# A change to a kernel

A Trainium2 kernel in raw Bass. Each change is traced through the code before it is run; then its result is given, and at the end why.

## The inputs

From the reference program:

~~~python
D_MODEL = 1024
BATCH = 1
SEQ = 1024
DEPTH = 1
DEC_BATCH = 8
DEC_SEQ = 16
PAST_LEN = 512
CHUNK = 64
HEAD_DIM = 64
N_HEADS = D_MODEL // HEAD_DIM
H_B = (5 * N_HEADS) // 16
H_C = (5 * N_HEADS) // 16
H_A = N_HEADS - H_B - H_C
D_MIX = N_HEADS * HEAD_DIM
D_IN = 3 * D_MIX + H_A
BAND_CHUNKS = 8
BAND = BAND_CHUNKS * CHUNK
REL_CLIP = 128
N_REL = 2 * REL_CLIP + 1
Q_BLOCK = 128
N_GROUPS = 4
EXPERTS_PER_GROUP = 4
N_EXPERTS = N_GROUPS * EXPERTS_PER_GROUP
TOP_K = 2
D_EXPERT = D_MODEL // 4
D_PLE = 256
FORGET_BIAS = 2.0
EPS = 1e-6
ATTN_SCALE = HEAD_DIM ** -0.5
NEG_INF = -1e30
kernel_name = 'streaming_hybrid_fox_band_stickbreak_hmoe'
~~~

The reference program's inputs, by name, type and shape:

~~~text
x_prompt: float32 [1, 1024, 1024]
x_sample: float32 [8, 16, 1024]
p_prompt: float32 [1, 1, 1024, 256]
p_sample: float32 [1, 8, 16, 256]
cache_a_k: float32 [1, 8, 512, 6, 64]
cache_a_v: float32 [1, 8, 512, 6, 64]
cache_a_logf: float32 [1, 8, 512, 6]
cache_b_k: float32 [1, 8, 512, 5, 64]
cache_b_v: float32 [1, 8, 512, 5, 64]
cache_c_k: float32 [1, 8, 512, 5, 64]
cache_c_v: float32 [1, 8, 512, 5, 64]
norm_mix: float32 [1, 1024]
w_in: float32 [1, 1024, 3078]
b_f: float32 [1, 6]
g_qa: float32 [1, 64]
g_ka: float32 [1, 64]
g_qb: float32 [1, 64]
g_kb: float32 [1, 64]
rel_bias: float32 [1, 5, 257]
g_mix_out: float32 [1, 1024]
w_out: float32 [1, 1024, 1024]
norm_ffn: float32 [1, 1024]
w_router_group: float32 [1, 1024, 4]
b_router_group: float32 [1, 4]
w_router_expert: float32 [1, 1024, 16]
b_router_expert: float32 [1, 16]
w_exp_gate: float32 [1, 16, 1024, 256]
w_exp_up: float32 [1, 16, 1024, 256]
w_exp_down: float32 [1, 16, 256, 1024]
w_ple: float32 [1, 256, 1024]
norm_ple: float32 [1, 1024]
w_ple_gate: float32 [1, 1024, 1024]
~~~

## The kernel

This version passes the check below. Parts that the changes do not touch are left out, as marked.

~~~python
from contextlib import ExitStack
import concourse.bass as bass
from concourse import mybir
F32 = mybir.dt.float32
F32R = mybir.dt.float32r
BF16 = mybir.dt.bfloat16
ACT = mybir.ActivationFunctionType
ALU = mybir.AluOpType
AX = mybir.AxisListType
ds = bass.ds
P = 128
D = 1024
KD = D // P
# ... lines 14 to 17 left out
NT = TOK // P
# ... lines 19 to 22 left out
DIN = 3 * D + HA
# ... lines 24 to 39 left out
def wait(e, sem, count, own=None):
    if isinstance(count, int) and count <= 0:
        return
    e.wait_ge(sem, count)
    if own is not None and not isinstance(count, int):
        e.sem_inc(own, 1)
class Steps:
    def __init__(self, e, sem, base, own=None):
        self.e, self.sem, self.base, self.n, self.own = e, sem, base, 0, own
# ... lines 49 to 65 left out
def constants(sb):
    c = {}
    c["ident"] = sb("ident", [P, P], F32)
# ... lines 69 to 82 left out
def fill_matrices(pool, c, s):
# ... lines 84 to 92 left out
    for name, v in (("ident", 0.0), ("identb", 0.0), ("ones", 1.0), ("keep_stick", 1.0), ("causal", 0.0),
                    ("causal_s", 0.0), ("same_s", 0.0), ("stick", 0.0), ("stick_s", 0.0)):
        s.then(pool.memset(c[name][:, :], v))
    for name in ("ident", "identb"):
# ... lines 97 to 107 left out
    s.then(pool.tensor_tensor(rows[:, 0:2], rows[:, 0:2], rows[:, 2:4], ALU.add))
    s.then(pool.tensor_tensor(c["parity"][:, 0:1], rows[:, 0:1], rows[:, 1:2], ALU.add))
    s.then(pool.tensor_scalar(c["parity"][:, 1:2], c["parity"][:, 0:1], -1.0, 1.0, ALU.mult, ALU.add))
# ... lines 111 to 117 left out
def projection(nc, c, a, dram, h, early):
    with ExitStack() as ctx:
        sb = lambda n, s, d=F32: ctx.enter_context(nc.sbuf_tensor(n, s, d))
        ps = lambda n, s: ctx.enter_context(nc.psum_tensor(n, s, F32))
        used = []
        def sem(n):
            used.append(ctx.enter_context(nc.semaphore(n)))
            return used[-1]
        two = range(2)
        W = 512
        NGRP = 6
        NU = NGRP * NT
# ... lines 130 to 132 left out
        ZS, XS, QS = 4, 3, 4
        w_raw = h[:, 0:4, :].rearrange("p g n -> p (g n)").rearrange("p (k n) -> p k n", k=KD)
        w_high = [early["w_high"], sb("w_high1", [P, KD, W], F32R)]
        w_low = [early["w_low"], sb("w_low1", [P, KD, W], F32R)]
# ... lines 137 to 144 left out
        xr = h[:, 4 + XS:NT, :]
        cs = xr[0:HA * NB].rearrange("p u d -> p (u d)")[:, 0:2 * (PAST + TS)].rearrange("p (i n) -> p i n", i=2)
        sqx = sb("sqx", [P, D], BF16)
# ... lines 148 to 216 left out
        units = [(g, n) for g in range(NGRP) for n in range(NT)]
# ... lines 218 to 223 left out
        with nc.Block() as block:
            @block.sync
            def _(sp):
# ... lines 227 to 233 left out
                def load_rows(n):
                    wait(sp, rows_scaled, n - 1)
                    sp.dma_start(xr[:, n % 2, :], a["x"][n * P:n * P + P, :]).then_inc(r_loaded[n % 2], 16)
# ... lines 237 to 244 left out
                for i, src in enumerate(("g_ka", "g_kb")):
                    sp.dma_start(gk[:, i, :], a[src].partition_broadcast(P)).then_inc(small_loaded, 16)
                for i, src in enumerate(("g_qa", "g_qb")):
# ... lines 248 to 251 left out
                sp.dma_start(f_raw[:, :, :], a["w_in"].rearrange("(k p) n -> p k n", p=P)[:, :, 3 * D:DIN]).then_inc(f_loaded, 16)
# ... lines 253 to 267 left out
                for U, (g, n) in enumerate(units):
# ... lines 269 to 321 left out
            def _(pool):
# ... lines 323 to 327 left out
                pool.sem_inc(matrices_made, 1)
# ... lines 329 to 334 left out
                pool.tensor_scalar(biasx[:, 0:EXT - REL], biasx[:, 0:EXT - REL], biasx[:, EXT - REL:EXT - REL + 1], None, ALU.add)\
                    .then_inc(bias_ready, 1)
            @block.tensor
            def _(pe):
                def group(U):
# ... lines 340 to 343 left out
                    for k in range(KD):
# ... lines 345 to 348 left out
                        for i, (xs, ws) in enumerate(((x_high, w_low), (x_low, w_high), (x_high, w_high))):
                            mm = pe.matmul(zp[:, U % 3, :], xs[:, k, n * P:n * P + P], ws[g % 2][:, k, :],
                                           start=(k == 0 and i == 0), stop=(k == KD - 1 and i == 2))
                    mm.then_inc(group_done, 1)
                def turn(U):
                    pe.wait_ge(z_ready, U + 1)
                    wait(pe, turned_taken, U - 1)
                    for j in range(4):
                        mm = pe.transpose(tp[:, U % 2, P * j:P * j + P], z[:, U % ZS, P * j:P * j + P], c["ident"][:, :])
                    mm.then_inc(turned, 1)
                for U, (g, n) in enumerate(units):
# ... lines 360 to 364 left out
                    if U == unit(0, 8):
                        pe.wait_ge(f_lower, 1)
                        for i, (lo, w) in enumerate(((0, W), (W, W), (2 * W, P))):
# ... lines 368 to 372 left out
                    if U == unit(1, 1):
                        pe.wait_ge(f_copied, 1)
                        for m in range(NT):
                            mm = pe.transpose(fp[:, 0, 2 * HA * m:2 * HA * m + 2 * HA], fT[:, P * m:P * m + P],
                                              c["ident"][0:2 * HA, 0:2 * HA])
                        mm.then_inc(f_turned, 1)
                    if U == unit(1, 4):
                        pe.wait_ge(logf_ready, 1)
                        for m in range(NT):
                            mm = pe.transpose(fp[0:HA, m // 4, P * (m % 4):P * (m % 4) + P], logf[:, m, :], c["ident"][:, :])
                        mm.then_inc(lf_turned, 1)
            @block.scalar
            def _(act):
# ... lines 386 to 390 left out
                def split_weights(g, k):
                    act.wait_ge(w_loaded[k // 2], 16 * (g + 1))
                    wait(act, group_done, NT * (g - 1))
                    act.activation(w_high[g % 2][:, k, :], w_raw[:, k, :], ACT.Copy, scale=gmix[:, k:k + 1]).then_inc(w_upper, 1)
                row_steps = Steps(act, row_chain, 0)
                def rows(n):
                    act.wait_ge(r_loaded[n % 2], 16 * (n // 2 + 1))
                    row_steps.then(act.activation(sqx[:, :], xr[:, n % 2, :], ACT.Square, accum_out=ssx[:, 0, n:n + 1]))
                    row_steps.then(act.activation(ssx[:, 1, n:n + 1], ssx[:, 0, n:n + 1], ACT.Ln, bias=c["eps"][:, :], scale=1.0 / D))
                    act.activation(ssx[:, 0, n:n + 1], ssx[:, 1, n:n + 1], ACT.Exp, scale=-0.5).then_inc(rows_scaled, 1)
                def split_x(n, ks=slice(0, KD)):
                    if n == 0 and ks.start == 0:
                        act.wait_ge(x_first, 16)
                    else:
                        act.wait_ge(x_loaded[n % XS], 16 * (n // XS + 1))
                    act.activation(x_high[:, ks, n * P:n * P + P], stage[n % XS][:, ks, :], ACT.Copy).then_inc(x_upper, 1)
                head_steps = Steps(act, head_chain, 0)
                def take(U):
                    g, n = units[U]
                    if g == 0:
                        act.wait_ge(rows_scaled, n + 1)
                    if U >= ZS:
                        if turns(U - ZS):
                            act.wait_ge(turned, U - ZS + 1)
                        wait(act, z_stored[U % ZS], 16 * stores_before(U))
                    act.wait_ge(group_done, U + 1)
                    act.activation(z[:, U % ZS, :], zp[:, U % 3, :], ACT.Copy, scale=ssx[:, 0, n:n + 1]).then_inc(group_taken, 1)
                def scales(U):
                    g, n = units[U]
                    if turns(U):
                        nh = NORMED[g % 2]
                        act.wait_ge(squares_ready, U + 1)
                        head_steps.then(act.activation(hss[:, 1, 0:nh], hss[:, 0, 0:nh], ACT.Ln, bias=c["eps"][:, :], scale=1.0 / HD))
                        act.activation(hss[:, 1, 0:nh], hss[:, 1, 0:nh], ACT.Exp, scale=-0.5).then_inc(heads_scaled, 1)
                for j in range(KD // 2):
                    load_weights(0, j)
                act.wait_ge(made, 3)
                split_x(0, slice(0, KH))
                act.wait_ge(gmix_loaded, 16)
                split_weights(0, 0)
                split_weights(0, 1)
                split_x(0, slice(KH, KD))
                for k in range(2, KD):
                    split_weights(0, k)
                split_x(1)
                rows(0)
                for j in range(KD // 2):
                    load_weights(1, j)
                for U, (g, n) in enumerate(units):
# ... lines 440 to 449 stand in the diff
                        act.activation(f_split[:, :, 0:HA], f_raw[:, :, :], ACT.Copy).then_inc(f_upper, 1)
                    if g > 0 and g + 1 < NGRP and n == 0:
                        load_weights(g + 1, 3)
                    if g + 2 < NGRP and n in (4, 6, 8):
                        load_weights(g + 2, n // 2 - 2)
                    if U == unit(1, 2):
                        log_steps = Steps(act, log_chain, 0)
                        t = lambda i: lft[:, i].rearrange("p n h -> p (n h)")
                        act.wait_ge(gates_in, 1)
                        log_steps.then(act.activation(t(1), t(0), ACT.Abs))
                        log_steps.then(act.activation(t(1), t(1), ACT.Exp, scale=-1.0))
                        act.activation(t(2), t(1), ACT.Ln, bias=c["one"][:, :]).then_inc(gates_log, 1)
            @block.vector
            def _(dve):
                def lower_x(n, ks=slice(0, KD)):
                    dve.wait_ge(x_upper, n + 2 if ks.stop == KD else 1)
                    dve.tensor_tensor(x_low[:, ks, n * P:n * P + P], stage[n % XS][:, ks, :],
                                      x_high[:, ks, n * P:n * P + P].bitcast(F32), ALU.subtract).then_inc(x_lower, 1)
                def lower_weights(g, k):
                    dve.wait_ge(w_upper, KD * g + k + 1)
                    dve.scalar_tensor_tensor(out=w_low[g % 2][:, k, :], in0=w_raw[:, k, :], scalar=gmix[:, k:k + 1],
                                             in1=w_high[g % 2][:, k, :].bitcast(F32), op0=ALU.mult, op1=ALU.subtract)\
                       .then_inc(w_lower, 1)
                norm_steps = Steps(dve, norm_chain, 0)
                def normalise(U):
                    g, n = units[U]
                    nh = NORMED[g % 2]
                    row = z[:, U % ZS, :]
                    dve.wait_ge(group_taken, U + 1)
                    wait(dve, heads_scaled, U)
                    norm_steps.then(dve.tensor_tensor(sq[:, 0:HD * nh], row[:, 0:HD * nh], row[:, 0:HD * nh], ALU.mult))
                    dve.tensor_reduce(hss[:, 0, 0:nh], sq[:, 0:HD * nh].rearrange("p (h d) -> p h d", d=HD), AX.X, ALU.add)\
                       .then_inc(squares_ready, 1)
                def scale_heads(U):
                    g, n = units[U]
                    nh = NORMED[g % 2]
                    row = z[:, U % ZS, :]
                    dve.wait_ge(heads_scaled, U + 1)
                    heads = row[:, 0:HD * nh].rearrange("p (h d) -> p h d", d=HD)
                    scaled = dve.tensor_tensor(heads, heads, hss[:, 1, 0:nh].unsqueeze(2).to_broadcast([P, nh, HD]), ALU.mult)
                    if g < 2:
                        scaled.then_inc(z_ready, 1)
                        return
                    norm_steps.then(scaled)
                    na = HA if g % 2 == 0 else 0
                    for i, (lo, hi) in enumerate(((0, na), (na, nh))):
                        if lo < hi:
                            part = row[:, HD * lo:HD * hi].rearrange("p (h d) -> p h d", d=HD)
                            ins = dve.tensor_tensor(part, part, gk[:, i, :].unsqueeze(1).to_broadcast([P, hi - lo, HD]), ALU.mult)
# ... lines 499 to 525 left out
                for U, (g, n) in enumerate(units):
# ... lines 527 to 532 left out
                    if g + 1 < NGRP and n > 0:
# ... lines 534 to 540 left out
                    if U == unit(1, 0):
                        dve.wait_ge(f_done, 1)
                        for i, (lo, w) in enumerate(((0, W), (W, W), (2 * W, P))):
                            ins = dve.tensor_copy(fT[:, lo:lo + w], fp[0:2 * HA, i, 0:w])
                        ins.then_inc(f_copied, 1)
                    if U == unit(1, 1):
# ... lines 547 to 549 left out
                        gate_steps.then(dve.tensor_tensor(lft[:, 0], both[:, :, 1, :], lft[:, 0], ALU.add))
                        gate_steps.then(dve.tensor_tensor(lft[:, 0], lft[:, 0], ssx[:, 0, :].unsqueeze(2).to_broadcast([P, NT, HA]),
                                                          ALU.mult))
                        dve.tensor_tensor(lft[:, 0], lft[:, 0], bf[:, :].unsqueeze(1).to_broadcast([P, NT, HA]), ALU.add)\
# ... lines 554 to 558 left out
                    if U == unit(1, 5):
                        dve.wait_ge(lf_turned, 1)
                        for i, (lo, w) in enumerate(((0, W), (W, W), (2 * W, P))):
                            ins = dve.tensor_copy(lfT[:, lo:lo + w], fp[0:HA, i, 0:w])
                        ins.then_inc(lf_ready, 1)
                    if U == unit(2, 1):
# ... lines 565 to 567 left out
                        sum_steps.then(dve.tensor_tensor_scan(cp[:, 0, :], ones, lfT[:, 0:SEQ], 0.0, ALU.mult, ALU.add))
                        dve.tensor_scalar(cp[:, 1, :], cp[:, 0, :], -1.0, None, ALU.mult).then_inc(sums_ready, 1)
                    if U == unit(2, 4):
# ... lines 571 to 574 left out
                        sum_steps.then(dve.tensor_tensor_scan(cs[:, 0, :], ones, lc[:, :], 0.0, ALU.mult, ALU.add))
# ... lines 576 to 589 left out
    for half in range(2):
# ... lines 591 to 603 left out
def heads(nc, c, a, dram, merged, released, early, late, mixw):
    name = "heads_"
    with ExitStack() as ctx:
        sb = lambda n, s, d=F32: ctx.enter_context(nc.sbuf_tensor(name + n, s, d))
        ps = lambda n, s: ctx.enter_context(nc.psum_tensor(name + n, s, F32))
        def sem(n):
            released.append(ctx.enter_context(nc.semaphore(name + n)))
            return released[-1]
        two = range(2)
# ... lines 613 to 641 left out
        for g, (h0, nh) in enumerate(pairs):
# ... lines 643 to 665 left out
        by_dve = [soft(U) and (G - piece0[U]) % 2 == 1 for G, (U, _) in enumerate(pieces)]
# ... lines 667 to 702 left out
        with nc.Block() as block:
            @block.sync
            def _(sp):
                def load_tokens(g):
# ... lines 707 to 729 left out
                    if g == 1:
                        for s, count_ in enumerate(early["rows_stored"]):
# ... lines 732 to 765 left out
            def _(pool):
                pool.memset(qm[0], 0.0)
                pool.memset(qm[1], 0.0).then_inc(ready, 1)
                for g, (h0, nh) in enumerate(pairs):
# ... lines 770 to 776 left out
            def _(pe):
                ident, identb = c["ident"], c["identb"]
# ... lines 779 to 822 left out
                def back(U):
                    if prompt(U):
                        pe.wait_ge(moved, prompts[U] + 1)
                        pe.transpose(op[:, U % 2, P:2 * P], oT[:, U % 2, :], ident[:, :]).then_inc(backed, 1)
                def turn(U):
                    for G in range(piece0[U], piece0[U + 1]):
# ... lines 829 to 831 left out
                        for x, (e, b) in enumerate(blocks[U][i:i + 4]):
# ... lines 833 to 836 left out
                            mm = pe.transpose(tp[:, G % 2, P * x:P * x + P], prob[:, U % RING, e, P * b:P * b + P], ident[:, :])
                        mm.then_inc(turned, 1)
                def values(U):
# ... lines 840 to 847 left out
                    at = {b: x for x, b in enumerate(blocks[U])}
# ... lines 849 to 929 left out
            def _(dve):
                def add_bias(U, e):
# ... lines 932 to 948 left out
                    dve.tensor_tensor_reduce(out=prob[:, U % RING, e, 0:w], in0=src, in1=off, scale=-1.0, scalar=-NEG,
                                             op0=ALU.add, op1=ALU.min, accum_out=least[:, U % 4, e:e + 1]).then_inc(biased, 1)
                def scan(U, e):
# ... lines 952 to 954 left out
                    dve.tensor_tensor_scan(down, down, c["zero"][:, :].to_broadcast([P, n]), 1.0, ALU.mult, ALU.add)\
# ... lines 956 to 974 left out
                def write(U):
# ... lines 976 to 982 left out
                    if not prompt(U):
# ... lines 984 to 993 left out
                        dve.tensor_tensor(out(QT), first_half[:, 0:nh, :], second_half[:, 0:nh, :], ALU.add).then_inc(written, 1)
# ... lines 995 to 1035 left out
    return (n + 1, 0, m + 1) if u else (n + 1, 1, m)
def over_tile_steps(e, step):
    step(0, 0, 0)
    step(1, 1, 0)
    with e.Fori(1, NT // 2) as m:
        step(2 * m, 0, m)
        step(2 * m + 1, 1, m)
    step(NT - 1, 0, NT // 2)
    step(NT, 1, NT // 2)
def among(x):
    return not isinstance(x, int) or 0 <= x < NT
def mixing(nc, c, a, dram, merged, h, logits, released, mixw, x_stored, wg_raw, g_ple, counts, gate_loaded):
    with ExitStack() as ctx:
        sb = lambda n, s, d=F32: ctx.enter_context(nc.sbuf_tensor("mix_" + n, s, d))
        ps = lambda n, s: ctx.enter_context(nc.psum_tensor("mix_" + n, s, F32))
        sem = lambda n: ctx.enter_context(nc.semaphore("mix_" + n))
        two = range(2)
        w_out, w_low, w_r, b_r, gmo, gff, gcol = (mixw[n] for n in ("w_out", "w_low", "w_r", "b_r", "gmo", "gff", "gcol"))
        w_high = [sb(f"w_high{i}", [P, KD, 512], F32R) for i in two]
        xr = sb("xr", [P, 2, D])
        xn = sb("xn", [P, 2, D])
        m2 = sb("m2", [P, D])
        mT = [sb(f"mT{u}", [P, KD, P], F32R) for u in two]
        mT_low = [sb(f"mT_low{u}", [P, KD, P], F32R) for u in two]
        hT = sb("hT", [P, KD, P])
        sq = mixw["spare"][:, 0:D]
        sm = sb("sm", [P, 2, 3])
        sh = sb("sh", [P, 2])
        zeros = mixw["spare"][0:ROWS, D:D + D // 4]
        tm = ps("tm", [P, 2, 512])
        tx = ps("tx", [P, 2, 512])
        om = ps("om", [P, 2, 512])
        lg = ps("lg", [P, 512])
        x_loaded = [sem(f"x_loaded{u}") for u in two]
        act_chain = sem("act_chain")
        row_chain = sem("row_chain")
        w_scaled = sem("w_scaled")
        m_scale = sem("m_scale")
        m_normed = sem("m_normed")
        m_turned = sem("m_turned")
        m_copied = sem("m_copied")
        m_lowered = sem("m_lowered")
        w_split = sem("w_split")
        w_lowered = sem("w_lowered")
        mixed = sem("mixed")
        h_ready = sem("h_ready")
        h_scale = sem("h_scale")
        h_turned = sem("h_turned")
        h_copied = sem("h_copied")
# ... lines 1085 to 1090 stand in the diff
        zeroed = sem("zeroed")
        with nc.Block() as block:
            @block.sync
            def _(sp):
                def load(n):
                    wait(sp, h_ready, n - 1)
                    sp.dma_start(xr[:, n % 2, :], a["x"][n * P:n * P + P, :]).then_inc(x_loaded[n % 2], 16)
                load(0)
                load(1)
                gv = a["w_ple_gate"].rearrange("(k p) n -> p k n", p=P)
                sp.dma_start(g_ple[:, :], a["norm_ple_cols"]).then_inc(gate_loaded, 16)
                for n in range(NT):
                    if n + 2 < NT:
                        load(n + 2)
                    if n in (2, 4):
                        i = n // 2 - 1
                        sp.dma_start(wg_raw[i], gv[:, :, 512 * i:512 * i + 512]).then_inc(gate_loaded, 16)
                    sp.wait_ge(x_normed, n + 1)
                    sp.dma_start(dram["x_rows"][n * P:n * P + P, :], xn[:, n % 2, :]).then_inc(x_stored[n % 2], 16)
            @block.tensor
            def _(pe):
                def turn(src, dst, ready, copied, n, done):
                    pe.wait_ge(ready, n + 1)
                    for half in two:
                        wait(pe, copied, 2 * (n - 1) + half + 1)
                        for j in range(4 * half, 4 * half + 4):
                            mm = pe.transpose(dst[:, half, P * (j % 4):P * (j % 4) + P], src(j), c["ident"][:, :])
                        mm.then_inc(done, 1)
                def turn_merged(n):
# ... lines 1120 to 1154 stand in the diff
                    s = Steps(act, act_chain, 6 * n)
                    u = n % 2
                    wait(act, m_normed, n - 1)
                    for g, (h0, nh) in enumerate(GROUPS):
                        s.then(act.activation(sq[:, 0:HD * nh], merged[:, n, HD * h0:HD * (h0 + nh)], ACT.Square,
                                              accum_out=sm[:, u, g:g + 1]))
                    s.then(act.activation(sm[:, u, 0:1], sm[:, u, 0:1], ACT.Ln, bias=c["eps"][:, :], scale=1.0 / (HD * HA)))
                    s.then(act.activation(sm[:, u, 1:3], sm[:, u, 1:3], ACT.Ln, bias=c["eps"][:, :], scale=1.0 / (HD * HB)))
                    s.then(act.activation(sm[:, u, :], sm[:, u, :], ACT.Exp, scale=-0.5))
                    act.sem_inc(m_scale, 1)
# ... lines 1165 to 1171 stand in the diff
                    s.then(act.activation(sh[:, u:u + 1], sh[:, u:u + 1], ACT.Ln, bias=c["eps"][:, :], scale=1.0 / D))
                    act.activation(sh[:, u:u + 1], sh[:, u:u + 1], ACT.Exp, scale=-0.5).then_inc(h_scale, 1)
                def copies(src, dst, turned, free, count, n, done):
                    for half in two:
                        act.wait_ge(turned, 2 * n + half + 1)
                        wait(act, free, count)
                        act.activation(dst[:, 4 * half:4 * half + 4, :].rearrange("p j n -> p (j n)"), src[:, half, :],
                                       ACT.Copy).then_inc(done, 1)
                def split(i):
                    for k in range(KD):
                        act.activation(w_high[i][:, k, :], w_out[i][:, k, :], ACT.Copy).then_inc(w_split, 1)
                group_scale(0)
                split(0)
                copies(tm, mT[0], m_turned, mixed, 0, 0, m_copied)
                split(1)
                for n in range(NT + 1):
                    if n > 0:
                        row_scale(n - 1)
                    if n + 1 < NT:
                        group_scale(n + 1)
                    if 0 < n < NT:
                        copies(tx, hT, h_turned, routed, n - 1, n - 1, h_copied)
                    if n + 1 < NT:
                        copies(tm, mT[(n + 1) % 2], m_turned, mixed, n, n + 1, m_copied)
            @block.vector
            def _(dve):
                def norm_heads(n):
                    dve.wait_ge(m_scale, n + 1)
                    wait(dve, m_turned, 2 * n)
                    for g, (h0, nh) in enumerate(GROUPS):
                        cols = slice(HD * h0, HD * (h0 + nh))
                        ins = dve.scalar_tensor_tensor(out=m2[:, cols], in0=merged[:, n, cols], scalar=sm[:, n % 2, g:g + 1],
                                                       in1=gmo[:, cols], op0=ALU.mult, op1=ALU.mult)
                    ins.then_inc(m_normed, 1)
                def norm_rows(n):
                    dve.wait_ge(h_scale, n + 1)
                    wait(dve, x_stored[n % 2], 16 * (n // 2))
                    dve.scalar_tensor_tensor(out=xn[:, n % 2, :], in0=h[:, n, :], scalar=sh[:, n % 2:n % 2 + 1], in1=gff[:, :],
# ... lines 1210 to 1224 stand in the diff
                    dve.scalar_tensor_tensor(out=logits[:, n, :], in0=lg[:, 0:NG + NE], scalar=sh[:, n % 2:n % 2 + 1], in1=b_r[:, :],
                                             op0=ALU.mult, op1=ALU.add).then_inc(logits_ready, 1)
                def lower_weights(i):
                    for k in range(KD):
                        dve.wait_ge(w_split, KD * i + k + 1)
                        dve.tensor_tensor(w_low[i][:, k, :], w_out[i][:, k, :], w_high[i][:, k, :].bitcast(F32), ALU.subtract)\
                           .then_inc(w_lowered, 1)
                def lower(n):
                    for half in two:
                        dve.wait_ge(m_copied, 2 * n + half + 1)
                        wait(dve, mixed, n - 1)
                        hi = mT[n % 2][:, 4 * half:4 * half + 4, :].rearrange("p j n -> p (j n)")
                        lo = mT_low[n % 2][:, 4 * half:4 * half + 4, :].rearrange("p j n -> p (j n)")
                        dve.tensor_tensor(lo, tm[:, half, :], hi.bitcast(F32), ALU.subtract).then_inc(m_lowered, 1)
                norm_heads(0)
                lower_weights(0)
                lower(0)
                lower_weights(1)
# ... lines 1243 to 1250 stand in the diff
                        norm_heads(n + 1)
                    if n < NT:
# ... lines 1253 to 1259 stand in the diff
                pool.iota(counts_i["desc"][:, :], pattern=[[-1, 4]], base=4, channel_multiplier=0)
                pool.iota(counts_i["step"][:, :], pattern=[[BS, NT]], base=0, channel_multiplier=0)
                pool.iota(counts_i["block"][:, :], pattern=[[1, 2 * SLOTBLOCKS]], base=0, channel_multiplier=0)
                pool.iota(counts_i["row"][:, :], pattern=[[1, ROWS]], base=0, channel_multiplier=0)
                pool.iota(counts_i["tile"][:, :], pattern=[[1, NT]], base=0, channel_multiplier=0)
                pool.iota(counts_i["lane"][:, :], pattern=[[0, 1]], base=0, channel_multiplier=1).then_inc(iotas, 1)
                pool.wait_ge(iotas, 1)
                for n in counts_i:
                    pool.tensor_copy(counts[n][:, :], counts_i[n][:, :])
                pool.memset(counts["ones"][:, :], 1.0)
                pool.memset(counts["root"][:, :], -0.5)
                pool.memset(zeros[:, :], 0.0).then_inc(zero_made, 1)
                pool.wait_ge(zero_made, 1)
                spread = zeros[:, :].unsqueeze(1).to_broadcast([ROWS, 4, D // 4])
                for j in range(4 * LEAST_PAIRS, 4 * PAIRS):
                    pool.dma_start(dram["grouped"][j * ROWS:(j + 1) * ROWS, :].rearrange("p (i n) -> p i n", i=4), spread)\
                        .then_inc(zeroed, 16)
                for s in released:
                    pool.sem_clear(s)
                pool.wait_ge(zeroed, 16 * 4 * (PAIRS - LEAST_PAIRS))
def moe(nc, c, a, dram, h, logits, gates, slots, owner, x_stored, wg_raw, wg, g_ple, counts, gate_loaded):
    with ExitStack() as ctx:
        sb = lambda n, s, d=F32: ctx.enter_context(nc.sbuf_tensor("moe_" + n, s, d))
        ps = lambda n, s: ctx.enter_context(nc.psum_tensor("moe_" + n, s, F32))
        sem = lambda n: ctx.enter_context(nc.semaphore("moe_" + n))
        two = range(2)
        U32 = mybir.dt.uint32
        SB2 = 2 * SLOTBLOCKS
        FT = DE // P
        KP = DP // P
        TG = KD // 2
        YC = 4
        ge, gs, t4, gh, le, l2, oh1, oh2 = (sb(n, [P, NT, 4]) for n in ("ge", "gs", "t4", "gh", "le", "l2", "oh1", "oh2"))
        m1, m2, pg, w1, den = (sb(n, [P, NT]) for n in ("m1", "m2", "pg", "w1", "den"))
        taken = sb("y", [P, 2 * D])
        spare = lambda lo, n: taken[:, lo:lo + n]
        t16, M1, M2 = (spare(NT * NE * i, NT * NE).rearrange("p (n g e) -> p n g e", n=NT, g=NG) for i in range(3))
        M, pos = (spare(NT * NE * i, NT * NE).rearrange("p (n e) -> p n e", n=NT) for i in (3, 4))
        cmp = spare(NT * NE * 5, NT * NE).rearrange("p (e n) -> p e n", e=NE)
        S = spare(NT * NE * 6, (NT + 1) * NE).rearrange("p (n e) -> p n e", n=NT + 1)
        cnt, nb, cum, start = (sb(n, [P, NE]) for n in ("cnt", "nb", "cum", "start"))
        bown = sb("bown", [P, SLOTBLOCKS])
        half_ = sb("half", [P, 1])
        slotf, part, row = (sb(n, [P, 2, NT]) for n in ("slotf", "part", "row"))
        part_i = sb("part_i", [P, 2, NT], mybir.dt.int32)
        token_f = sb("token_f", [ROWS, SB2])
        table = sb("table", [ROWS, SB2], U32)
        index = sb("index", [ROWS, 2, 2], U32)
        lane, tiles = counts["lane"], counts["tile"]
        with nc.sbuf_tensor("moe_room_low", [P, 14 * D], F32R) as low:
            wd_low = [low[:, 8 * D + 2 * D * u:10 * D + 2 * D * u].rearrange("p (f n) -> p f n", f=FT) for u in two]
        room = sb("room", [P, 14 * D])
        cols = lambda lo, n: room[:, lo:lo + n]
        wgu = [cols(4 * D * u, 4 * D).rearrange("p (k f) -> p k f", k=KD) for u in two]
        wd = [cols(8 * D + 2 * D * u, 2 * D).rearrange("p (f n) -> p f n", f=FT) for u in two]
        xg = cols(12 * D, 2 * D)[0:ROWS, :].rearrange("p (t n) -> p t n", t=2)
        wp = cols(0, 2 * D).rearrange("p (k n) -> p k n", k=KP)
        pT = cols(2 * D, 2 * D).rearrange("p (i k n) -> p i k n", i=8, k=KP)
        pq = cols(4 * D, 6 * D).rearrange("p (n d) -> p n d", n=6)
        rows = [cols(10 * D + 2 * D * u, 2 * D).rearrange("p (k n) -> p k n", k=2) for u in two]
# ... lines 1320 to 1328 left out
        sq = turned_x[:, 0:D]
        gate_e = [turned_x[:, D + D * u:2 * D + D * u] for u in two]
# ... lines 1331 to 1333 left out
        hT_both = sb("wd_high", [P, 4 * D], F32R)
        wd_high = [hT_both[:, 2 * D * u:2 * D * u + 2 * D].rearrange("p (f n) -> p f n", f=FT) for u in two]
        hT = [hT_both[:, D * u:D * u + D].rearrange("p (k n) -> p k n", k=KD) for u in two]
        hT_low = [hT_both[:, 2 * D + D * u:3 * D + D * u].rearrange("p (k n) -> p k n", k=KD) for u in two]
# ... lines 1338 to 1387 left out
        h_turned = sem("h_turned")
        h_copied = sem("h_copied")
# ... lines 1390 to 1411 left out
        with nc.Block() as block:
# ... lines 1413 to 1441 left out
            def _(pool):
# ... lines 1443 to 1475 left out
                def scale(n):
                    s = Steps(pool, scale_chain, n)
                    pool.wait_ge(squared, n + 1)
                    s.then(pool.tensor_scalar(rstd[:, n:n + 1], ssq[:, n:n + 1], 1.0 / D, EPS, ALU.mult, ALU.add))
# ... lines 1480 to 1486 left out
            def _(pe):
                def turn(b, u, m, groups):
                    if 0 in groups:
                        pe.wait_ge(x_loaded, 32 * (b + 1))
                    for g in groups:
                        wait(pe, copied, TG * b + g - 1)
                        for k in (2 * g, 2 * g + 1):
                            for t in two:
                                col = BS * (k % 2) + ROWS * t
                                mm = pe.transpose(tp[:, g % 2, col:col + ROWS], xg[:, t, P * k:P * k + P],
                                                  c["ident"][0:ROWS, 0:ROWS])
# ... lines 1498 to 1503 left out
                def down(b, u, m):
                    pe.wait_ge(hidden, b + 1)
                    pe.wait_ge(down_lowered, b + 1)
                    for t in two:
                        for half in two:
                            wait(pe, y_taken, YC * b + 2 * t + half - 1)
                            for f in range(FT):
                                for i, (xs, ws) in enumerate(((hid_high, wd_low), (hid_low, wd_high), (hid_high, wd_high))):
                                    mm = pe.matmul(yp[0:ROWS, half, :], xs[:, BS * f + ROWS * t:BS * f + ROWS * t + ROWS],
                                                   ws[u][:, f, 512 * half:512 * half + 512], start=(f == 0 and i == 0),
# ... lines 1514 to 1539 left out
                def turn_rows(n):
                    pe.wait_ge(added, n + 1)
                    for half in two:
                        wait(pe, h_lowered, 2 * (n - 1) + half + 1)
                        for j in range(4 * half, 4 * half + 4):
                            mm = pe.transpose(tp[:, half, P * (j % 4):P * (j % 4) + P], h[:, n, P * j:P * j + P], c["ident"][:, :])
                        mm.then_inc(h_turned, 1)
                def gate(n, half):
# ... lines 1548 to 1551 left out
                    for k in range(KD):
                        for i, (xs, ws) in enumerate(((hT, wg), (hT_low, wg_high), (hT, wg_high))):
                            mm = pe.matmul(gu[:, u, half, :], xs[u][:, k, :], ws[half][:, k, :],
# ... lines 1555 to 1580 left out
                turn_rows(0)
                for n in range(NT):
                    gate(n, 0)
                    if n + 1 < NT:
                        turn_rows(n + 1)
# ... lines 1586 to 1589 left out
            def _(act):
# ... lines 1591 to 1616 left out
                def copy_rows(n):
                    for half in two:
                        act.wait_ge(h_turned, 2 * n + half + 1)
                        wait(act, gated, n - 1)
                        act.activation(hT[n % 2][:, 4 * half:4 * half + 4, :].rearrange("p j n -> p (j n)"), tp[:, half, :],
                                       ACT.Copy).then_inc(h_copied, 1)
# ... lines 1623 to 1660 left out
            def _(dve):
# ... lines 1662 to 1687 left out
                def add(n):
                    s = Steps(dve, add_chain, n)
                    dve.wait_ge(gathered[n % 2], 32 * (n // 2 + 1))
                    s.then(dve.scalar_tensor_tensor(out=h[:, n, :], in0=rows[n % 2][:, 0, :], scalar=gates[:, 0, n:n + 1],
                                                    in1=h[:, n, :], op0=ALU.mult, op1=ALU.add))
                    dve.scalar_tensor_tensor(out=h[:, n, :], in0=rows[n % 2][:, 1, :], scalar=gates[:, 1, n:n + 1],
                                             in1=h[:, n, :], op0=ALU.mult, op1=ALU.add).then_inc(added, 1)
                def lower(n):
                    for half in two:
                        dve.wait_ge(h_copied, 2 * n + half + 1)
                        wait(dve, gated, n - 1)
                        hi = hT[n % 2][:, 4 * half:4 * half + 4, :].rearrange("p j n -> p (j n)")
                        lo = hT_low[n % 2][:, 4 * half:4 * half + 4, :].rearrange("p j n -> p (j n)")
                        dve.tensor_tensor(lo, tp[:, half, :], hi.bitcast(F32), ALU.subtract).then_inc(h_lowered, 1)
                def finish(n):
# ... lines 1703 to 1708 left out
                    dve.tensor_tensor(yo[:, u, :], yo[:, u, :], h[:, n, :], ALU.add).then_inc(finished, 1)
# ... lines 1710 to 1723 left out
                dve.sem_inc(to_act, 1)
                dve.wait_ge(from_act, 1)
                t(dve.tensor_reduce(pg[:, :], gs[:, :, :], AX.X, ALU.add))
                t(dve.reciprocal(pg[:, :], pg[:, :]))
                t(dve.tensor_tensor(t16[:, :, :, :], E4, gh[:, :, :].unsqueeze(3).to_broadcast([P, NT, NG, EG]), ALU.mult))
                t(dve.tensor_reduce(le[:, :, :], t16[:, :, :, :].rearrange("p n g e -> p n e g"), AX.X, ALU.add))
                first_max(le[:, :, :], m1, oh1)
                t(dve.scalar_tensor_tensor(out=l2[:, :, :].rearrange("p n e -> p (n e)"), in0=oh1[:, :, :].rearrange("p n e -> p (n e)"),
                                           scalar=NEG, in1=le[:, :, :].rearrange("p n e -> p (n e)"), op0=ALU.mult, op1=ALU.add))
                first_max(l2[:, :, :], m2, oh2)
                t(dve.tensor_tensor(m1[:, :], m2[:, :], m1[:, :], ALU.subtract))
                dve.sem_inc(to_act, 1)
                dve.wait_ge(from_act, 2)
                t(dve.tensor_scalar(den[:, :], w1[:, :], 1.0, None, ALU.add))
# ... lines 1738 to 1744 left out
                t(dve.tensor_tensor(M[:, :, :], f(M1), f(M2), ALU.add))
                t(dve.memset(S[:, 0, :], 0.0))
                for n in range(NT):
                    t(dve.tensor_tensor(S[:, n + 1, :], S[:, n, :], M[:, n, :], ALU.add))
                dve.sem_inc(chosen, 1)
# ... lines 1750 to 1753 left out
                t(dve.tensor_reduce(nb[:, :], cmp[:, :, :], AX.X, ALU.add))
                t(dve.tensor_tensor_scan(cum[:, :], counts["ones"][:, :], nb[:, :], 0.0, ALU.mult, ALU.add))
                t(dve.tensor_tensor(bcmp[:, :, :], counts["block"][:, 0:SLOTBLOCKS].unsqueeze(2).to_broadcast([P, SLOTBLOCKS, NE]),
                                    cum[:, :].unsqueeze(1).to_broadcast([P, SLOTBLOCKS, NE]), ALU.is_ge))
                t(dve.tensor_reduce(bown[:, :], bcmp[:, :, :], AX.X, ALU.add))
                t(dve.tensor_scalar(bown[:, :], bown[:, :], float(NE - 1), None, ALU.min))
                t(dve.tensor_copy(owner[:, 0:SLOTBLOCKS], bown[0:1, :]))
                t(dve.tensor_scalar(half_[:, :], cum[:, NE - 1:NE], 0.5, 0.25 - LEAST_PAIRS, ALU.mult, ALU.add))
                t(dve.tensor_copy(owner[:, SLOTBLOCKS:SLOTBLOCKS + 1], half_[0:1, :]))
                dve.sem_inc(owned, 1)
                t(dve.tensor_tensor(start[:, :], cum[:, :], nb[:, :], ALU.subtract))
                t(dve.tensor_scalar(start[:, :], start[:, :], float(BS), None, ALU.mult))
                t(dve.tensor_tensor(pos[:, :, :], rank[:, 0:NT * NE].rearrange("p (n e) -> p n e", e=NE),
                                    start[:, :].unsqueeze(1).to_broadcast([P, NT, NE]), ALU.add))
                for k, Mk in enumerate((M1, M2)):
                    t(dve.tensor_tensor(f(Mk), f(Mk), pos[:, :, :], ALU.mult))
                    t(dve.tensor_reduce(slotf[:, k, :], f(Mk), AX.X, ALU.add))
                t(dve.tensor_scalar(part[:, :, :], slotf[:, :, :], -0.5 * (ROWS - 1), 1.0 / ROWS, ALU.add, ALU.mult))
                t(dve.tensor_copy(part_i[:, :, :], part[:, :, :]))
                t(dve.tensor_copy(part[:, :, :], part_i[:, :, :]))
                t(dve.scalar_tensor_tensor(out=row[:, :, :], in0=part[:, :, :], scalar=-float(ROWS), in1=slotf[:, :, :],
                                           op0=ALU.mult, op1=ALU.add))
                for k in two:
                    t(dve.tensor_tensor(at_part[:, k, :, :], counts["block"][:, :].unsqueeze(1).to_broadcast([P, NT, SB2]),
                                        part[:, k, :].unsqueeze(2).to_broadcast([P, NT, SB2]), ALU.is_equal))
                    dve.sem_inc(at_part_made, 1)
                    t(dve.tensor_tensor(at_row[:, k, :, :], counts["row"][:, :].unsqueeze(1).to_broadcast([P, NT, ROWS]),
                                        row[:, k, :].unsqueeze(2).to_broadcast([P, NT, ROWS]), ALU.is_equal))
                    dve.sem_inc(at_row_made, 1)
# ... lines 1783 to 1785 left out
                t(dve.tensor_tensor(token_f[:, :], token_f[:, :], tab[0:ROWS, SB2:2 * SB2], ALU.add))
                t(dve.tensor_copy(table[:, :], token_f[:, :]))
                dve.sem_inc(table_ready, 1)
                over_blocks(dve, step)
                add(0)
                lower(0)
                for n in range(NT):
                    if n + 1 < NT:
                        add(n + 1)
                        lower(n + 1)
                    finish(n)
def program(nc, a, dram):
    with ExitStack() as ctx:
        sb = lambda n, s, d=F32: ctx.enter_context(nc.sbuf_tensor(n, s, d))
        sem = lambda n: ctx.enter_context(nc.semaphore(n))
# ... lines 1801 to 1803 left out
        h = sb("h", [P, NT, D])
# ... lines 1805 to 1813 left out
        wg = [sb(n, [P, KD, 512], F32R) for n in ("w_high", "w_low")]
        with ExitStack() as both:
            early = {"w_high": wg[0], "w_low": wg[1]}
            early |= {n: both.enter_context(nc.sbuf_tensor(n, [P, 4 * 512], F32)) for n in ("ring", "z")}
# ... lines 1818 to 1821 left out
            early["bias"] = flat("w_high")[:, 0:2 * (TOK + PAST)].rearrange("p (e n) -> p e n", e=2)
            early["qT"], early["kT"] = flat("w_low")[:, 0:TOK], flat("w_low")[:, TOK:2 * TOK]
            early["qT1"] = flat("w_low")[:, 2 * TOK:3 * TOK]
            early["qm"] = [flat("w_high")[:, lo:lo + 2 * P].rearrange("p (e n) -> p e n", e=2)
                           for lo in (2 * (TOK + PAST), 2 * (TOK + PAST) + 2 * P)]
            released = projection(nc, c, a, dram, h, early)
            sbb = lambda n, s, d=F32: both.enter_context(nc.sbuf_tensor(n, s, d))
            with nc.sbuf_tensor("past1", [P, KD * 512], F32) as past1, nc.sbuf_tensor("w_out1", [P, KD, 512], F32) as wide:
                pass
            w_low = [sbb(f"w_out_low{i}", [P, KD, 512], F32R) for i in range(2)]
# ... lines 1832 to 1835 left out
            mixw = {"w_out": [past1[:, :].rearrange("p (k n) -> p k n", k=KD), wide[:, :, :]],
                    "w_low": [w[:, :, :] for w in w_low], "w_r": sbb("w_router", [P, KD, NG + NE]), "b_r": sbb("b_router", [P, NG + NE]),
                    "spare": early["z"], "gmo": k1[:, 0:D], "gff": v1[:, 0:D], "gcol": sbb("norm_ffn_cols", [P, KD])}
# ... lines 1839 to 1843 left out
def kernel(**inputs):
# ... lines 1845 to 1848 left out
    x = np.concatenate([i["x_prompt"][0], i["x_sample"].reshape(NB * TS, D)])
# ... lines 1850 to 1871 left out
    outs = {"y": (TOK, D), "k_all": (TOK, D), "v_all": (TOK, D), "logf_all": (TOK, HA)}
    scratch = {"qkT": (2 * KD, P, TOK), "lfs": (HA, NB * TS), "negc": (HA, TOK), "c_past": (HA, NB, PAST),
               "bias_row": (HB, EXT), "bias": (HB, P, EXT), "x_rows": (TOK, D), "grouped": (2 * PAIRS * BS, D)}
# ... lines 1875 to 1889 left out
    res = [y[:SEQ].reshape(1, SEQ, D), y[SEQ:].reshape(NB, TS, D)]
# ... lines 1891 to 1896 left out
~~~

## The check

Each version is built for the chip and then run in the instruction-level simulator with its race detector on. The run must end, and the outputs must be finite and agree with the reference within bounds. A version can fail by a data race, a semaphore race, a deadlock, NaN or inf, wrong values, a read of memory that it has not written, or a refusal by the build. The simulator fills memory that was never written with NaN and refuses most reads of bytes that still belong to an earlier tile.

## Change 1, to the kernel above

~~~diff
--- before.py
+++ after.py
@@ -440,10 +440,10 @@
                     if g == 0 and n + 2 < NT:
                         split_x(n + 2)
                     take(U)
+                    if g + 1 < NGRP and n > 0:
+                        split_weights(g + 1, n - 1)
                     if g == 0 and n + 1 < NT:
                         rows(n + 1)
-                    if g + 1 < NGRP and n > 0:
-                        split_weights(g + 1, n - 1)
                     scales(U)
                     if U == unit(0, 2):
                         act.wait_ge(f_scaled, 1)
@@ -1085,6 +1085,8 @@
         x_normed = sem("x_normed")
         routed = sem("routed")
         logits_ready = sem("logits_ready")
+        half_mixed = sem("half_mixed")
+        half_ready = sem("half_ready")
         counts_i = {n: sb(n + "_i", [P, w], mybir.dt.int32) for n, w in COUNTS}
         iotas = sem("iotas")
         zero_made = sem("zero_made")
@@ -1120,35 +1122,51 @@
                     turn(lambda j: m2[:, P * j:P * j + P], tm, m_normed, m_lowered, n, m_turned)
                 def turn_rows(n):
                     turn(lambda j: h[:, n, P * j:P * j + P], tx, h_ready, h_copied, n, h_turned)
-                def mix(n):
-                    for half in two:
-                        pe.wait_ge(m_lowered, 2 * n + 2)
-                        wait(pe, h_ready, n)
-                        for k in range(KD):
-                            if n == 0:
-                                pe.wait_ge(w_lowered, KD * half + k + 1)
-                            for i, (ms, ws) in enumerate(((mT, w_low), (mT_low, w_high), (mT, w_high))):
-                                mm = pe.matmul(om[:, half, :], ms[n % 2][:, k, :], ws[half][:, k, :],
-                                               start=(k == 0 and i == 0), stop=(k == KD - 1 and i == 2))
-                    mm.then_inc(mixed, 1)
+                def mix(n, half, ks=range(KD)):
+                    pe.wait_ge(m_lowered, 2 * n + 2)
+                    wait(pe, h_ready, n)
+                    for k in ks:
+                        if n == 0:
+                            pe.wait_ge(w_lowered, KD * half + k + 1)
+                        for i, (ms, ws) in enumerate(((mT, w_low), (mT_low, w_high), (mT, w_high))):
+                            mm = pe.matmul(om[:, half, :], ms[n % 2][:, k, :], ws[half][:, k, :],
+                                           start=(k == 0 and i == 0), stop=(k == KD - 1 and i == 2))
+                    return mm
+                def turn_last(half):
+                    n = NT - 1
+                    pe.wait_ge(half_ready, half + 1)
+                    wait(pe, h_copied, 2 * (n - 1) + half + 1)
+                    for j in range(4 * half, 4 * half + 4):
+                        mm = pe.transpose(tx[:, half, P * (j % 4):P * (j % 4) + P], h[:, n, P * j:P * j + P], c["ident"][:, :])
+                    mm.then_inc(h_turned, 1)
                 def route(n):
                     if n == 0:
                         pe.wait_ge(w_scaled, 1)
-                    pe.wait_ge(h_copied, 2 * n + 2)
+                    pe.wait_ge(h_copied, 2 * n + (1 if n == NT - 1 else 2))
                     wait(pe, logits_ready, n)
                     for k in range(KD):
+                        if n == NT - 1 and k == KD // 2:
+                            pe.wait_ge(h_copied, 2 * n + 2)
                         mm = pe.matmul(lg[:, 0:NG + NE], hT[:, k, :], w_r[:, k, :], start=(k == 0), stop=(k == KD - 1))
                     mm.then_inc(routed, 1)
                 turn_merged(0)
-                for n in range(NT + 1):
-                    if n < NT:
-                        mix(n)
+                for n in range(NT - 1):
+                    mix(n, 0)
+                    mix(n, 1).then_inc(mixed, 1)
                     if n > 0:
                         turn_rows(n - 1)
-                    if n + 1 < NT:
-                        turn_merged(n + 1)
+                    turn_merged(n + 1)
                     if n > 0:
                         route(n - 1)
+                n = NT - 1
+                mix(n, 0).then_inc(half_mixed, 1)
+                turn_rows(n - 1)
+                mix(n, 1, range(0, KD // 2))
+                route(n - 1)
+                turn_last(0)
+                mix(n, 1, range(KD // 2, KD)).then_inc(mixed, 1)
+                turn_last(1)
+                route(n)
             @block.scalar
             def _(act):
                 def group_scale(n):
@@ -1165,7 +1183,10 @@
                 def row_scale(n):
                     s = Steps(act, row_chain, 2 * n)
                     u = n % 2
-                    act.wait_ge(h_ready, n + 1)
+                    if n == NT - 1:
+                        act.wait_ge(half_ready, 2)
+                    else:
+                        act.wait_ge(h_ready, n + 1)
                     wait(act, x_normed, n - 1)
                     wait(act, logits_ready, n - 1)
                     s.then(act.activation(sq[:, :], h[:, n, :], ACT.Square, accum_out=sh[:, u:u + 1]))
@@ -1210,15 +1231,23 @@
                                              op0=ALU.mult, op1=ALU.mult).then_inc(x_normed, 1)
                 def residual(n):
                     dve.wait_ge(x_loaded[n % 2], 16 * (n // 2 + 1))
+                    if n == NT - 1:
+                        dve.wait_ge(half_mixed, 1)
+                        dve.tensor_tensor(h[:, n, 0:512], om[:, 0, :], xr[:, n % 2, 0:512], ALU.add).then_inc(half_ready, 1)
+                        take_logits(n - 1)
+                        copy_last(0)
+                        dve.wait_ge(mixed, n + 1)
+                        dve.tensor_tensor(h[:, n, 512:D], om[:, 1, :], xr[:, n % 2, 512:D], ALU.add).then_inc(half_ready, 1)
+                        copy_last(1)
+                        return
                     dve.wait_ge(mixed, n + 1)
                     dve.tensor_tensor(h[:, n, :], om[:, :, :].rearrange("p a w -> p (a w)"), xr[:, n % 2, :], ALU.add)\
                        .then_inc(h_ready, 1)
-                def copy_last():
-                    for half in two:
-                        dve.wait_ge(h_turned, 2 * (NT - 1) + half + 1)
-                        dve.wait_ge(routed, NT - 1)
-                        dve.tensor_copy(hT[:, 4 * half:4 * half + 4, :].rearrange("p j n -> p (j n)"), tx[:, half, :])\
-                           .then_inc(h_copied, 1)
+                def copy_last(half):
+                    dve.wait_ge(h_turned, 2 * (NT - 1) + half + 1)
+                    dve.wait_ge(routed, NT - 1)
+                    dve.tensor_copy(hT[:, 4 * half:4 * half + 4, :].rearrange("p j n -> p (j n)"), tx[:, half, :])\
+                       .then_inc(h_copied, 1)
                 def take_logits(n):
                     dve.wait_ge(routed, n + 1)
                     dve.wait_ge(h_scale, n + 1)
@@ -1243,8 +1272,6 @@
                 dve.tensor_tensor(w_r[:, :, :], w_r[:, :, :], gcol[:, :].unsqueeze(2).to_broadcast([P, KD, NG + NE]), ALU.mult)\
                    .then_inc(w_scaled, 1)
                 for n in range(NT + 1):
-                    if n == NT:
-                        copy_last()
                     if n > 0:
                         norm_rows(n - 1)
                     if n + 1 < NT:
@@ -1253,7 +1280,7 @@
                         residual(n)
                     if n + 1 < NT:
                         lower(n + 1)
-                    if n > 0:
+                    if n > 0 and n != NT - 1:
                         take_logits(n - 1)
             @block.gpsimd
             def _(pool):
~~~

### Trace

1. Hunks, in order.
 - Projection, ACT loop: `split_weights(g + 1, n - 1)` moves ahead of `rows(n + 1)`. Touches w_high, w_raw, sqx, ssx, w_upper, rows_scaled.
 - Two semaphores: half_mixed, half_ready.
 - PE: `mix(n, half, ks)` returns its matmul; new `turn_last`; `route` has split h_copied waits for the last tile; the last tile is peeled off the loop. Touches om, tx, lg, hT, mixed, h_turned.
 - ACT `row_scale`: the last tile waits half_ready.
 - DVE `residual`: the last tile adds in halves, with `take_logits(n - 1)` and `copy_last(half)` inside it.
 - DVE loop: the `copy_last()` call goes and `take_logits` is skipped at n == NT-1.

2. Sizes. TOK = 1024 + 8·16 = 1152, so NT = 9 and the last tile is 8. KD = 8. om and tx are [P, 2, 512] fp32, so each half is 2 KiB, one bank. lg is one more bank. No PSUM or SBUF tensor is added.

3. Projection. `rows` runs only with g == 0, so for g ≥ 1 the ACT order is unchanged. With g = 0, `split_weights(1, k)` waits `w_loaded[k // 2]` ≥ 32, and its group_done count is NT·0, which `wait` skips. The `load_weights(1, j)` calls that fill w_raw stand before the loop on the same queue. At n = 1 it splits k = 0, at n = 8 k = 7. Could it now wait on something that `rows(n + 1)` provides? Its printed waits need no rows_scaled, and the loads were issued earlier in ACT's stream. The body of load_weights is left out, but its place is unchanged. `take(n + 1)` waits rows_scaled n + 2, still produced in iteration n before it. w_upper increments keep their order, so `KD * g + k + 1` in lower_weights still matches. Closed.

4. PE loop, first, middle and last trips. n = 0: mix(0,0), mix(0,1) with mixed = 1, turn_merged(1). n = 4: mix(4,·), turn_rows(3), turn_merged(5), route(3). n = 7: mix(7,·) with mixed = 8, turn_rows(6), turn_merged(8), route(6). Same calls as before. The increment still sits on half 1's last matmul, after half 0 in issue order; the Trainium skill, on TensorE, states that MATMULs complete in program order, so mixed covers both halves.

5. PE tail with values.
 - mix(8,0): m_lowered ≥ 18, h_ready ≥ 8; half_mixed = 1.
 - turn_rows(7): h_ready ≥ 8, h_copied ≥ 13 and 14; h_turned = 15, 16.
 - mix(8,1, k 0..3): no increment.
 - route(7): h_copied ≥ 16, logits_ready ≥ 7; routed = 8.
 - turn_last(0): half_ready ≥ 1, h_copied ≥ 15; h_turned = 17.
 - mix(8,1, k 4..7): mixed = 9.
 - turn_last(1): half_ready ≥ 2, h_copied ≥ 16; h_turned = 18.
 - route(8): h_copied ≥ 17, logits_ready ≥ 8, and at k = 4 h_copied ≥ 18; routed = 9.

6. DVE. n = 7: norm_rows(6), norm_heads(8), residual(7) with h_ready = 8, lower(8) with m_lowered = 18, take_logits(6) with logits_ready = 7. n = 8: norm_rows(7) (h_scale ≥ 8), half_mixed ≥ 1, half add, half_ready = 1, take_logits(7) (routed ≥ 8), copy_last(0) (h_turned ≥ 17), mixed ≥ 9, second add, half_ready = 2, copy_last(1) (h_turned ≥ 18). n = 9: norm_rows(8), take_logits(8). Each logits tile is taken once, since `n != NT - 1` skips exactly the one moved.

7. Is there a cycle? ACT at n = 8: row_scale(7) needs h_ready 8, x_normed 6 and logits_ready 6, all from DVE before its trip n = 8. copies(7) needs h_turned 15, 16 and routed 7, so h_copied reaches 16 without help from DVE's trip 8. Then PE route(7) clears, needing logits_ready 7 from DVE's trip 7. DVE norm_rows(7) gets h_scale 8, the half add follows half_mixed, take_logits(7) follows route(7). PE turn_last(0) gets half_ready 1; copy_last(0) gets h_turned 17; the rest of mix(8,1) waits only on conditions already met; DVE then sees mixed 9. half_ready 2 releases turn_last(1) and ACT's row_scale(8), which also needs x_normed 7 and logits_ready 7. route(8) has logits_ready 8 from take_logits(7). h_scale = 9 and routed = 9 release DVE's last trip. No cycle.

8. h_ready now ends at 8. Does any consumer ask for 9? mix asks at most 8; turn_rows stops at n = 7 and asks 8; SP `load` asks at most 7; `row_scale(8)` goes by half_ready. None is stranded.

9. Accumulation split over om[:,1]. `start` is true only at k = 0, i = 0; the second call starts at k = 4, so no start. Does the interposed route(7) or turn_last(0) clear its bits? On PSUM, the Trainium skill says that a first matmul clears only the 2 KiB bank holding its output; those write lg and tx[:,0]. mT[0] and mT_low[0] have no later writer, as tile 9 does not exist. The sum survives intact.

10. PSUM sharing. The DVE read of om[:,0] overlaps PE writes to om[:,1]: two banks. mix(8,0) overwrites om[:,0] after h_ready 8, hence after residual(7). turn_last(0) writes tx[:,0] after h_copied 15 and turn_last(1) writes tx[:,1] after 16, so ACT's reads are over. copy_last(0) reads bank 0 of tx while turn_last(1) could write bank 1. route(8) writes lg after take_logits(7) has read it. Every pair is ordered or in separate banks.

11. hT. copy_last(0) overwrites k 0..3 after routed 8, so route(7) is over. copy_last(1) writes k 4..7 while route(8) may read k 0..3: disjoint bytes, and k = 4 waits h_copied 18.

12. h_copied has two incrementing engines. Could DVE's 17 arrive before ACT's 16 and satisfy a wait wrongly? copy_last waits routed ≥ 8, which route(7) gives only after h_copied ≥ 16, so ACT's increments precede DVE's. half_ready is DVE's alone, and its second increment follows mixed 9, which follows turn_last(0)'s wait for the first.

13. h[:,8]: turn_last(0) reads columns 0..511 after half_ready 1; turn_last(1) columns 512..1023 after 2. row_scale(8) reads all after 2, and norm_rows(8) after h_scale 9. xr slot 0: `x_loaded[0]` ≥ 80 matches loads 0, 2, 4, 6, 8. sh slot 0: row_scale(8) waits x_normed 7 and logits_ready 7, which end tile 6's readers; take_logits(7) uses slot 1.

14. Names and legality. take_logits and copy_last are defined before residual is called. Each half add has one PSUM input and one SBUF input, fp32. The full semaphore total is not printed; two more is small growth.

15. Forecast: a pass. The riskiest new access is DVE's read of om[:,0] beside PE's open group in om[:,1]; `half_mixed` and the bank split close it. Next is copy_last(1) beside route(8), closed by `pe.wait_ge(h_copied, 2 * n + 2)` at k = 4. The remaining doubt is the unprinted load_weights body and semaphore total.

Verdict before the run: it passes the check (chance of passing: 92 in 100).

### Result

The version passed the check. It also gave the right result on a Trainium2 chip.

## Why change 1 passed

A near version failed with a data race:

~~~text
RaceCondition: Single-core race (core 0)
READ(h) without proper synchronization with prior op WRITE(h) which is DVE instruction #828, but this READ is only synchronized with DVE instructions through #825.
Prior Instruction I-9199 : DVE TensorTensor wait:S[mix_mixed]>=9 out=[dt.float32@h_set+8704:[[9216, 128], [1, 512]]] in=[dt.float32@mix_om_set+512:[[1024, 128], [1, 512]], dt.float32@mix_xr_set+512:[[2048, 128], [1, 512]]] op=AluOpType.add  update:S[mix_half_ready]++1
[cut]
~~~

From that version to this one:

~~~diff
--- before.py
+++ after.py
@@ -1184,5 +1184,8 @@
                     s = Steps(act, row_chain, 2 * n)
                     u = n % 2
-                    act.wait_ge(h_ready, n + 1)
+                    if n == NT - 1:
+                        act.wait_ge(half_ready, 2)
+                    else:
+                        act.wait_ge(h_ready, n + 1)
                     wait(act, x_normed, n - 1)
                     wait(act, logits_ready, n - 1)
@@ -1236,5 +1239,4 @@
                         dve.wait_ge(mixed, n + 1)
                         dve.tensor_tensor(h[:, n, 512:D], om[:, 1, :], xr[:, n % 2, 512:D], ALU.add).then_inc(half_ready, 1)
-                        dve.sem_inc(h_ready, 1)
                         copy_last(1)
                         return
~~~

The easiest place to break is ACT's `row_scale(8)`, whose Square reads all of `h[:, 8, :]` just after DVE writes the second half. `act.wait_ge(half_ready, 2)` keeps it right. Both `half_ready` increments ride on the adds by `.then_inc(half_ready, 1)`, and they come from one in-order queue, so the value 2 means that both halves are written.

The near version waited there for `h_ready` at 9, and the ninth increment came from a bare `dve.sem_inc(h_ready, 1)` after the add. Its message names the write: #828, waiting `S[mix_mixed]>=9`, out at 8704 = 8·1024 + 512, updating `mix_half_ready`. The READ, ordered only through #825, is not named; it is likely that Square, since `turn_last(1)` already waited for `half_ready`.

The rule is the Trainium skill's, on PSUM: an increment attached to an engine instruction fires on its completion, while one on a separate sequencer instruction can fire with earlier work still in flight. It agrees with the message. The near version on a chip: not run.

Ordinary tiles attach `h_ready` to the add itself, so `h_ready` still serves for them. `h_ready` ends at 8, and no remaining wait asks for 9.

The trace in hindsight. Right cause: step 13 decided it, with `row_scale(8)` reading after `half_ready` 2, and step 8 showed that nothing still needs `h_ready` at 9. Neither step says that the increment sits on the add, the very point on which the near version failed, and the last step ranked the om banks as riskier.

Step 10 is false on one point, without effect on its verdict: `copy_last(0)` cannot run beside `turn_last(1)`, which waits for `half_ready` 2, and that increment rides on the add that DVE issues after `copy_last(0)`. Recounted: 1024 + 128 = 1152 rows and 9 tiles, which the message's 9216 = 9·1024 bears out; h_copied 13 to 18; xr's 80.

Step 3 leaned on the unprinted body of load_weights, and step 14 on an unprinted semaphore total. The build and the run settle the total, and the run shows no fault from the moved split.

To carry over. When a change splits a tile's last write into parts and moves its readers to another semaphore, check for each reader that the increment it waits for is attached to the writing instruction or a later compute instruction of its engine, not a bare `sem_inc` placed after it with no wait or drain between.
